# A change to a kernel

A Trainium2 kernel in raw Bass. Each change is traced through the code before it is run; then its result is given, and at the end why.

## The inputs

From the reference program:

~~~python
D_MODEL = 1024
BATCH = 1
SEQ = 1024
DEPTH = 1
DEC_BATCH = 8
DEC_SEQ = 4
PAST_LEN = 512
PAGE_SIZE = 128
NSA_HEADS = 8
NSA_KV_HEADS = 2
NSA_GROUP = NSA_HEADS // NSA_KV_HEADS
NSA_HEAD_DIM = 64
NSA_WIDTH = NSA_HEADS * NSA_HEAD_DIM
NSA_KV_WIDTH = NSA_KV_HEADS * NSA_HEAD_DIM
CMP_BLOCK = 32
CMP_STRIDE = 16
CMP_HIDDEN = 2 * NSA_HEAD_DIM
SEL_BLOCK = 64
SEL_TOPN = 16
WINDOW = 512
GLA_HEADS = 4
GLA_KEY_WIDTH = D_MODEL // 2
GLA_VAL_WIDTH = D_MODEL
GLA_DK = GLA_KEY_WIDTH // GLA_HEADS
GLA_DV = GLA_VAL_WIDTH // GLA_HEADS
GLA_GATE_RANK = 16
GLA_GATE_TAU = 16.0
GLA_CHUNK = 32
Q_BLOCK = 128
NORM_EPS = 1e-6
NEG_INF = -1e30
TINY = 1e-30
FORCE_BONUS = 1e4
IN_SIZES = (NSA_WIDTH, 6 * NSA_KV_WIDTH, 3 * NSA_HEADS, NSA_WIDTH, GLA_KEY_WIDTH, GLA_KEY_WIDTH, GLA_VAL_WIDTH, GLA_GATE_RANK, GLA_VAL_WIDTH, 2 * D_MODEL)
D_IN = NSA_WIDTH * 2 + 6 * NSA_KV_WIDTH + 3 * NSA_HEADS + 2 * GLA_KEY_WIDTH + 2 * GLA_VAL_WIDTH + GLA_GATE_RANK + 2 * D_MODEL
~~~

The reference program's inputs, by name, type and shape:

~~~text
x_prompt: float32 [1, 1024, 1024]
x_sample: float32 [8, 4, 1024]
cache_k_cmp: float32 [1, 40, 128, 2, 64]
cache_v_cmp: float32 [1, 40, 128, 2, 64]
cache_k_slc: float32 [1, 40, 128, 2, 64]
cache_v_slc: float32 [1, 40, 128, 2, 64]
cache_k_win: float32 [1, 8, 512, 2, 64]
cache_v_win: float32 [1, 8, 512, 2, 64]
state_gla: float32 [1, 8, 4, 128, 256]
page_table: int32 [8, 4]
norm_g: float32 [1, 1024]
w_in: float32 [1, 1024, 6952]
phi_k_pe: float32 [1, 32, 64]
phi_k_w1: float32 [1, 2048, 128]
phi_k_w2: float32 [1, 128, 64]
phi_v_pe: float32 [1, 32, 64]
phi_v_w1: float32 [1, 2048, 128]
phi_v_w2: float32 [1, 128, 64]
gla_alpha_up: float32 [1, 16, 512]
gla_alpha_b: float32 [1, 512]
gla_norm_g: float32 [1, 256]
w_branch_a: float32 [1, 512, 1024]
w_branch_b: float32 [1, 1024, 1024]
w_out: float32 [1, 1024, 1024]
final_norm_g: float32 [1024]
~~~

## The kernel

This version passes the check below. Parts that the changes do not touch are left out, as marked.

~~~python
from contextlib import ExitStack
import concourse.bass as bass
from concourse import mybir
F32 = mybir.dt.float32
FR = mybir.dt.float32r
I32 = mybir.dt.int32
ALU = mybir.AluOpType
ACT = mybir.ActivationFunctionType
AX = mybir.AxisListType.X
P = 128
D = 1024
KT = D // P
SEQ = 1024
PT = SEQ // P
DB, DS = 8, 4
ST = DB * DS
TILES = PT + 1
TOK = SEQ + ST
NF = TOK // 3
PAST, PAGE, NPAGES, NPOOL = 512, 128, 4, 40
H, G, R, HD = 8, 2, 4, 64
CB, CS = 32, 16
NCP = (SEQ - CB) // CS + 1
NCS = (PAST + DS - CB) // CS + 1
WIN = 512
GH, DK, DV = 4, 128, 256
RANK, TAU = 16, 16.0
CH = 32
EPS, BIG, TINY = 1e-6, 1e30, 1e-30
# ... lines 30 to 34 left out
def slope_of(r, g):
    return 2.0 ** -(R * g + r + 1)
def hybrid_step(nc, a, outs):
# ... lines 38 to 47 left out
    def sem(name):
        if name not in sem_names:
            sem_names[name] = spare.pop() if spare else ctx.enter_context(
                nc.semaphore(name if stage == 0 else f"{name}_{stage}"))
        return sem_names[name]
# ... lines 53 to 59 left out
    def at(name, shape, offset, dt=F32):
        return nc.alloc_sbuf_tensor_at(name, shape, dt, offset=SB0 + offset)
# ... lines 62 to 68 left out
    with ctx:
        ps = ctx.enter_context(nc.psum_tensor("ps", [P, 8, 512], F32))
        ident = at("ident", [P, P], 0)
# ... lines 72 to 80 left out
        RING = HH + 67584
# ... lines 82 to 84 left out
        REST = RING + 28672
# ... lines 86 to 88 left out
        NP = 44
# ... lines 90 to 106 left out
        NK = PAST + ST
# ... lines 108 to 123 left out
        tiles = [Tile("key", j, w_cols(w_in, C_KV + P * c)) for j, c in enumerate((0, 1, 2, 4, 3, 5))]
# ... lines 125 to 140 left out
        class Ring:
# ... lines 142 to 147 left out
            def start(self, eng, c):
                t = self.tiles[c]
                view = self.raw[:, c % self.nraw, 0:t.kt * t.m].rearrange("p (k c) -> p k c", c=t.m)
                for rows, col, n, src in t.parts:
                    eng.dma_start(view[rows, :, col:col + n], src).then_inc(sem(f"{self.of}w_loaded{c % self.nraw}"), 16)
# ... lines 153 to 163 left out
            def low(self, dve, c):
# ... lines 165 to 184 left out
        qT = at("qT", [P, R, TOK], REST)
        kT = at("kT", [P, 2, TOK], REST + 16896)
        vtok = at("vtok", [P, TILES, 256], REST + 25344)
# ... lines 188 to 210 left out
        w1 = at("w1", [P, 16, P], REST + 43008)
# ... lines 212 to 218 left out
        def w1_high(act, kv):
            act.wait_ge(sem("w1_loaded"), 16 * (kv + 1))
            for j in range(2):
                nc.scalar.activation(w1H[j][:, :, :], w1[:, 8 * j:8 * j + 8, :], ACT.Copy).then_inc(sem("w1_high"), 1)
        def bias_rows(dve, link, kv):
# ... lines 224 to 226 left out
            for s in range(16):
                col = pe2[:, kv, s:s + 1]
# ... lines 229 to 240 left out
        NU = 3 * NP
        unit = {"pe": 0, "act": 0, "dve": 0, "sp": 0}
# ... lines 243 to 254 left out
        def units(name, count):
            first = unit[name]
            unit[name] = min(NU, first + count)
            return range(first, unit[name])
        def pe_units(pe, count=1):
            for u in units("pe", count):
                c, n, t, bank = unit_of(u)
                if n == 0:
                    pe.wait_ge(sem("w_low"), c + 1)
                if u >= 2:
                    unit_out(pe, u - 2)
                ring.products(c, n, bank, hH, hL).then_inc(sem("u_done"), 1)
        def act_units(act, count=1):
            for u in units("act", count):
                c, n, t, bank = unit_of(u)
                act.wait_ge(sem("u_done"), u + 1)
                slot_stored(act, u)
                func = ACT.Sigmoid if t.kind in ("za", "zb", "ma", "mb") else ACT.Copy
                nc.scalar.activation(stg[:, u % NSTG, :], ps[:, bank, 0:NF], func,
                                     scale=DK ** -0.5 if t.kind == "gq" else 1.0).then_inc(sem("f_act"), 1)
                if n == 2 and c + 2 < NT:
                    ring.high(act, c + 2)
        def dve_units(dve, count=1):
            for u in units("dve", count):
                c, n, t, bank = unit_of(u)
                if t.kind in ("za", "zb"):
                    dve.wait_ge(sem("f_act"), u + 1)
                    z, x = stg[:, u % NSTG, :], ps[:, bank, 0:NF]
                    if t.kind == "za":
                        ins = nc.vector.tensor_tensor(z, x, z, ALU.mult)
                    else:
                        ins = nc.vector.scalar_tensor_tensor(out=z, in0=x, scalar=gn_col[:, t.i % 2:t.i % 2 + 1], in1=z,
                                                             op0=ALU.mult, op1=ALU.mult)
                    ins.then_inc(sem("f_dve"), 1)
                if n == 2 and c + 2 < NT:
                    ring.low(dve, c + 2)
        def sp_units(sp, count=1):
            for u in units("sp", count):
                c, n, t, bank = unit_of(u)
                if n == 0 and c + 3 < NT:
                    ring.load(sp, c + 3)
                unit_out(sp, u)
                sp.dma_start(p_spill[c - FIRST][:, NF * n:NF * n + NF], stg[:, u % NSTG, :])\
                    .then_inc(sem(f"p_stored{u % NSTG}"), 16)
# ... lines 299 to 306 left out
        def _(pe):
# ... lines 308 to 380 left out
        def _(pool):
            pool.memset(ssq, 1.0).then_inc(sem("consts"), 1)
            for m in (ident, tri):
                pool.memset(m[:, :], 0.0 if m is ident else 1.0).then_inc(sem("consts0"), 1)
# ... lines 385 to 400 left out
            for r in range(R):
                for g in range(G):
                    pool.memset(slope[:, G * r + g:G * r + g + 1], slope_of(r, g)).then_inc(sem("slopes"), 1)
# ... lines 404 to 419 left out
        def _(dve):
# ... lines 421 to 495 left out
        def _(act):
# ... lines 497 to 544 left out
            for c in range(FIRST):
                for t in keys_turned(c):
                    n = rows_of(t)
                    act.wait_ge(sem("tok_done"), t + 1)
                    nc.scalar.activation(vtok[0:n, t, :], ps[0:n, 7, 0:256], ACT.Copy).then_inc(sem("v_copied"), 1)
# ... lines 550 to 557 left out
                if t.kind == "q":
                    dst, scale = qT[:, t.i, :], qs_col[:, t.i:t.i + 1]
                else:
                    dst, scale = fm_tile(t.i), 1.0
                nc.scalar.activation(split3(dst), banks(c % 2, t.m), ACT.Copy, scale=scale).then_inc(sem("t_act"), 1)
# ... lines 563 to 572 left out
        def _(sp):
# ... lines 574 to 588 left out
            def store_tokens():
                for j, (pd, sd) in enumerate(((p_kc, s_kc), (p_vc, s_vc), (p_ks, s_ks), (p_kw, s_kw),
                                              (p_vs, s_vs), (p_vw, s_vw))):
                    src, col = (ktok, P * j) if j < 4 else (vtok, P * (j - 4))
# ... lines 593 to 632 left out
        def _(pe):
# ... lines 634 to 645 left out
            def hidden(st):
# ... lines 647 to 658 left out
                first = 0 if half == 0 else 4
# ... lines 660 to 709 left out
        def _(pool):
# ... lines 711 to 744 left out
        def _(dve):
# ... lines 746 to 804 left out
            for g in range(G):
                rows = slice(HD * g, HD * g + HD)
# ... lines 807 to 826 left out
            for g in range(G):
                rows = slice(HD * g, HD * g + NCP)
                c = slice(HD * g, HD * g + HD)
                nc.vector.tensor_copy(vc[rows, c], ps[rows, 1, c]).then_inc(sem("c2_copied"), 1)
# ... lines 831 to 834 left out
        def _(act):
# ... lines 836 to 851 left out
            def activations(st):
# ... lines 853 to 858 left out
                spans += [(ps[:, 0, P + 32 * NB * g:P + 32 * NB * g + 32 * NB].rearrange("p (b c) -> p b c", b=NB)
                           [:, :, 0:NCS], 128 + NS2 * g + NSH * half, NB) for g in range(G)]
                for src, c0, n in spans:
                    for i, func in enumerate((ACT.Identity, ACT.Sigmoid)):
                        dst = hid[:, i, c0:c0 + NCP] if n == 1 else \
                            hid[:, i, c0:c0 + NSH].rearrange("p (b c) -> p b c", b=NB)
                        nc.scalar.activation(dst, src, func, bias=cbias[:, kv:kv + 1]).then_inc(sem("hid_read"), 1)
# ... lines 866 to 869 left out
            act_units(act)
# ... lines 871 to 873 left out
            act_units(act)
            kX_high(1)
            activations(1)
            act_units(act)
            batches(2)
            w1_high(act, 1)
            act_units(act, 3)
            activations(2)
            batches(3)
            act_units(act)
# ... lines 884 to 886 left out
            act_units(act, 3)
        @block.sync
        def _(sp):
# ... lines 890 to 892 left out
            sp.dma_start(grow, gate_spill.rearrange("(q b) x t c -> (b x t) q c", q=2)).then_inc(sem("grow_loaded"), 16)
            sp_units(sp, 6)
            sp.wait_ge(sem("hid_done"), 2)
            load_w1(sp, 1)
            sp_units(sp, 12)
# ... lines 898 to 907 stand in the diff
        cdist = at("cdist", [P, 2, 512], REST + 96288)
        tmp = at("tmp", [P, 2, 512], REST + 96288)
# ... lines 910 to 920 stand in the diff
        ZU = [(0, 2), (1, 2)] + [(gp, br) for gp in range(2) for br in range(2)]
        PU = [(gp, br) for gp, br in ZU if br < 2]
        def fetch_pages(eng, n, which, dst):
            gp, br = PU[n]
# ... lines 925 to 928 left out
            for b in range(NB):
                B = NB * gp + b
                if br == 0:
                    ins = eng.indirect_dma_start(
                        dst[:, b, :], None, a[f"cache_{which}_slc"].rearrange("o n (s j) g d -> (o n s) (j g d)", j=4),
                        bass.IndirectOffsetOnAxis(ap=idx[:, B:B + 1], axis=0))
                else:
# ... lines 936 to 957 stand in the diff
        def _(pe):
            def cmp_scores(i):
                if i >= 2:
                    pe.wait_ge(sem("cmp_scored"), i - 1)
                for r in range(R):
                    mm = nc.tensor.matmul(ps[:, i % 2, P * r:P * r + P], qT[:, r, P * i:P * i + P],
                                          kc[:, r, :, :].rearrange("p g c -> p (g c)"), start=True, stop=True)
                mm.then_inc(sem("cmp_qk"), 1)
            def cmp_turn(i):
# ... lines 967 to 969 left out
                for r in range(R):
                    mm = nc.tensor.transpose(ps[:, 4 + i % 2, P * r:P * r + P], cP[:, i % 2, P * r:P * r + P],
                                             ident[:, :])
                mm.then_inc(sem("cmp_T"), 1)
            def cmp_values(i):
# ... lines 975 to 977 left out
                nc.tensor.matmul(ps[:, 6 + i % 2, :], vc[:, :], pPT[:, i % 2, 0, :], start=True, stop=True)\
# ... lines 979 to 981 left out
            pe_units(pe, 3)
            for i in range(PT + 1):
                if i < PT:
                    cmp_turn(i)
                if i + 2 < PT:
                    cmp_scores(i + 2)
# ... lines 988 to 1037 stand in the diff
                pe.wait_ge(sem("pT_act"), min(last_cut(4 * j + 3) + 2, ncut))
                for br in range(2):
                    for i in range(2):
                        col = P * (2 * br + i)
                        for g in range(G):
                            mm = nc.tensor.matmul(ps[HD * g:HD * g + HD, 4, col:col + P],
                                                  wcol[:, j % 2, g, br, i:i + 1].to_broadcast([P, HD]), ident[:, :],
# ... lines 1045 to 1061 stand in the diff
        def _(pool):
            link = linker(pool, "pool_link")
            for s in cleared:
                pool.sem_clear(s)
            nc.gpsimd.memset(aupR[:, :], 0.0).then_inc(sem("aup_zero"), 1)
            for i in range(PT):
# ... lines 1068 to 1073 left out
                nc.gpsimd.affine_select(out=v, in_=v, compare_op=ALU.is_ge, fill=BIG, base=P * i - (CB - 1),
# ... lines 1075 to 1078 left out
            bs, bw = dist[:, 0:SEQ], dist[:, SEQ:SEQ + P]
            link(nc.gpsimd.iota(bs, pattern=[[-1, SEQ]], base=SEQ - P, channel_multiplier=1,
                                allow_small_or_imprecise_dtypes=True))
            link(nc.gpsimd.affine_select(out=bw, in_=bs[:, SEQ - P - WIN:SEQ - WIN], compare_op=ALU.is_gt,
                                         fill=BIG, base=0, pattern=[[1, P]], channel_multiplier=-1))
            nc.gpsimd.affine_select(out=bs[:, SEQ - P:SEQ], in_=bs[:, SEQ - P:SEQ], compare_op=ALU.is_ge,
                                    fill=BIG, base=0, pattern=[[-1, P]], channel_multiplier=1)\
                .then_inc(sem("dist_ready"), 1)
            def add(j):
# ... lines 1088 to 1090 left out
                pool.wait_ge(sem("O_out"), j + 1)
                link(nc.gpsimd.tensor_tensor(t[:, 0:2 * P], t[:, 0:2 * P], t[:, 2 * P:4 * P], ALU.add))
                nc.gpsimd.tensor_tensor(o, o, t[:, 0:2 * P], ALU.add).then_inc(sem("o_added"), 1)
            pool.wait_ge(sem("cmp_out"), PT)
            for j in range(4 * R - 2):
                add(j)
            pool.wait_ge(sem("w_low"), NT)
            fetch_pages(pool, 0, "k", raw[:, :, :].rearrange("p n (b c) -> p (n b) c", c=512))
            add(4 * R - 2)
            pool.wait_ge(sem("u_done"), NU)
# ... lines 1101 to 1103 left out
        def _(dve):
# ... lines 1105 to 1108 left out
            def cmp_score(i):
# ... lines 1110 to 1114 left out
                nc.vector.tensor_tensor(t, ps[:, i % 2, :], cdist[:, i % 2, :], ALU.add).then_inc(sem("cmp_scored"), 1)
# ... lines 1116 to 1122 left out
            def cmp_weights(i):
# ... lines 1124 to 1131 left out
                link(nc.vector.tensor_reduce(l, v8(e), AX, ALU.add))
                link(nc.vector.tensor_scalar(l, l, TINY, None, ALU.max))
                link(nc.vector.reciprocal(l, l))
                link(nc.vector.tensor_tensor(rg(l), rg(l), gate[:, i, 0:8].rearrange("p (g r) -> p r g", g=G), ALU.mult))
                if i >= 2:
                    dve.wait_ge(sem("cmp_T"), i - 1)
# ... lines 1138 to 1140 left out
            cmp_weights(0)
            cmp_weights(1)
            dve_units(dve, 3)
            for i in range(PT):
                if i + 2 < PT:
# ... lines 1146 to 1176 stand in the diff
                    dve.wait_ge(sem("w_spread"), j - 1)
                dve.wait_ge(sem("probs"), 8 * j + 8)
                for g in range(G):
                    l, w = lcol[:, j % 2, g, :, :], wcol[:, j % 2, g, :, :]
                    link(nc.vector.tensor_scalar(w, l, TINY, None, ALU.max))
                    link(nc.vector.reciprocal(w, w))
                    ins = nc.vector.tensor_tensor(w, w, gate[:, 2 * ip:2 * ip + 2, 8 + R * g + r:24:8].rearrange(
                        "p i b -> p b i"), ALU.mult)
                    if g == 0:
                        link(ins)
                ins.then_inc(sem("w_ready"), 1)
            def drain(j):
                dve.wait_ge(sem("w_copied"), j + 1)
                dve.wait_ge(sem("av_done"), last_cut(4 * j + 3) + 1)
                nc.vector.tensor_tensor(tmp[:, j % 2, :], tmp[:, j % 2, :], ps[:, 6 + j % 2, :], ALU.mult)\
                    .then_inc(sem("O_out"), 1)
            def decode_queries():
                dve.wait_ge(sem("Qb_zero"), 1)
                for r in range(R):
                    for g in range(G):
                        rows = slice(HD * g, HD * g + HD)
                        c0 = DS * R * g + DS * r
                        nc.vector.tensor_scalar(Qb[rows, :, c0:c0 + DS],
                                                qT[rows, r, SEQ:TOK].rearrange("p (b t) -> p b t", t=DS),
# ... lines 1201 to 1217 stand in the diff
        @block.scalar
        def _(act):
            copy = lambda dst, src: nc.scalar.activation(dst, src, ACT.Copy)
            def cmp_exp(i):
                act.wait_ge(sem("cmp_sub"), i + 1)
                if i >= 2:
                    act.wait_ge(sem("cmp_probs"), i - 1)
                nc.scalar.activation(cE[:, i % 2, :], cD[:, i % 2, :], ACT.Exp, scale=-1.0).then_inc(sem("cmp_exp"), 1)
            def cmp_copy(i):
                act.wait_ge(sem("cmp_T"), i + 1)
                if i >= 2:
                    act.wait_ge(sem("cmp_av"), i - 1)
                copy(pPT[:, i % 2, 0, :], ps[:, 4 + i % 2, :]).then_inc(sem("cmp_pT"), 1)
# ... lines 1231 to 1236 left out
            act_units(act, 3)
            for i in range(PT):
# ... lines 1239 to 1242 left out
                    cmp_store(i - 1)
                act_units(act)
            cmp_store(PT - 1)
            act_units(act)
            act.wait_ge(sem("aup_loaded"), 48)
# ... lines 1248 to 1280 stand in the diff
        @block.sync
        def _(sp):
            sp.wait_ge(sem("aup_zero"), 1)
# ... lines 1284 to 1290 stand in the diff
            sp.wait_ge(sem("o_added"), 4 * R)
        spare.extend(cleared)
        kp = [at("kp0", [P, 4, 512], RING), at("kp1", [P, 4, 512], HH)]
        kpT = at("kpT", [P, 2, NB, 512], HH + 24576)
        zbias = at("zbias", [P, 2, 2, NK], HH + 40960)
# ... lines 1296 to 1301 left out
        orow = at("orow", [P, 2, HD], 212064)
        w0, w1 = (zcol[:, c:c + 1] for c in (9, 10))
# ... lines 1304 to 1512 left out
        def gates_out(act, h):
# ... lines 1514 to 1518 left out
            if h < EARLY:
                for n in range(3):
                    act.wait_ge(sem("g_done"), 3 * h + n + 1)
                    nc.scalar.activation(zl[:, NF * n:NF * n + NF], ps[:, gate_bank(h, n), 0:NF], ACT.Identity,
                                         bias=ab_col[:, h:h + 1]).then_inc(sem("zl_part" if n < 2 else "zl_copied"), 1)
# ... lines 1524 to 1527 left out
        def log1p(act, h):
            act.wait_ge(sem("minus_abs"), h + 1)
            nc.scalar.activation(ls[:, :], ls[:, :], ACT.Exp).then_inc(sem("act_link"), 1)
            act.wait_ge(sem("act_link"), h + 1)
            nc.scalar.activation(ls[:, :], ls[:, :], ACT.Ln, bias=1.0).then_inc(sem("log1p_ready"), 1)
        def exps(act, h):
# ... lines 1534 to 1536 left out
            nc.scalar.activation(eb[:, :], bsum[:, :], ACT.Exp, scale=1.0 / TAU).then_inc(sem("from_act"), 1)
            nc.scalar.activation(e1[:, :], bsum[:, :], ACT.Exp, scale=-1.0 / TAU).then_inc(sem("from_act"), 1)
        def tail_exps(act, h):
            act.wait_ge(sem("to_act"), 2 * h + 2)
            nc.scalar.activation(ls[:, :], ls[:, :], ACT.Exp, scale=1.0 / TAU).then_inc(sem("from_act"), 1)
# ... lines 1542 to 1561 left out
        def _(pe):
# ... lines 1563 to 1575 left out
            def scores(u):
                gp, br = ZU[u]
                if br < 2:
                    u2 = PU.index(ZU[u])
                    pe.wait_ge(sem("kpT_copied"), NB * (u2 + 1))
                if u >= 1:
                    pe.wait_ge(sem("z_scored"), u)
                for b in range(NB):
                    rows = slice(32 * b, 32 * b + 32)
                    q = Qb[:, NB * gp + b, :]
                    if br == 2:
                        mm = nc.tensor.matmul(ps[rows, 0, 0:NCS], q, kcs[:, NB * gp + b, :], start=True, stop=True)
                    else:
                        nc.tensor.matmul(ps[rows, 0, 0:PAST], q, kpT[:, u2 % 2, b, :], start=True, stop=True)
                        mm = nc.tensor.matmul(ps[rows, 1, 0:ST], q, kT[:, br, SEQ:TOK], start=True, stop=True)
                mm.then_inc(sem("z_qk"), 1)
            def turn_probs(u):
# ... lines 1593 to 1597 left out
                if br == 2:
                    mm = nc.tensor.transpose(ps[0:NCS, 7, 0:P], zP[:, u % 2, 0:NCS], ident[:, :])
                else:
                    for j in range(4):
                        nc.tensor.transpose(ps[:, 7, P * j:P * j + P], zP[:, u % 2, P * j:P * j + P], ident[:, :])
                    mm = nc.tensor.transpose(ps[0:ST, 6, 2 * P:3 * P], zP[:, u % 2, PAST:NK], ident[:, :])
                mm.then_inc(sem("zPT_done"), 1)
            def values(u):
                gp, br = ZU[u]
                pe.wait_ge(sem("zPT_copied"), u + 1)
                if br == 2:
                    for b in range(NB):
                        rows = slice(32 * b, 32 * b + 32)
                        mm = nc.tensor.matmul(ps[rows, 6, 0:P], zPT[0:NCS, 0, rows], vcs[:, NB * gp + b, :],
                                              start=True, stop=True)
                else:
                    u2 = PU.index(ZU[u])
                    pe.wait_ge(sem(f"vp_loaded{u2 % 2}"), 16 * NB * (u2 // 2 + 1))
                    for j in range(5):
                        for b in range(NB):
                            rows = slice(32 * b, 32 * b + 32)
                            if j < 4:
                                mm = nc.tensor.matmul(ps[rows, 6, 0:P], zPT[:, j, rows],
                                                      vp[:, u2 % 2, b, P * j:P * j + P], start=(j == 0), stop=False)
                            else:
# ... lines 1623 to 1629 stand in the diff
            unit_out(pe, NU - 2)
            unit_out(pe, NU - 1)
            gates(pe, 0)
            pe.wait_ge(sem("O_out"), 4 * R)
            for u in range(len(ZU)):
# ... lines 1635 to 1637 left out
                if u + 1 < len(ZU):
                    scores(u + 1)
                values(u)
# ... lines 1641 to 1657 left out
        def _(pool):
# ... lines 1659 to 1663 left out
            link(nc.gpsimd.tensor_scalar(zx[:, :], zx[:, :], t_row, None, ALU.add))
            new = slice(PAST, NK)
# ... lines 1666 to 1687 left out
            link(nc.gpsimd.affine_select(out=tris[:, :].rearrange("p (b t) -> p b t", t=DS),
                                         in_=tris[:, :].rearrange("p (b t) -> p b t", t=DS), compare_op=ALU.is_ge,
                                         fill=0.0, base=0, pattern=[[-DS, DB], [0, DS]], channel_multiplier=1))
# ... lines 1691 to 1694 left out
            for n in range(2):
                pool.wait_ge(sem(f"p_stored{n}"), 16 * ((NU - n + NSTG - 1) // NSTG))
# ... lines 1697 to 1700 left out
        def _(dve):
            link = linker(dve, "dve_link")
            link(nc.vector.memset(orow[:, :, :], 0.0))
            def score(u):
                gp, br = ZU[u]
                nk = NCS if br == 2 else NK
                dve.wait_ge(sem("z_qk"), u + 1)
                if u >= 2:
                    dve.wait_ge(sem("z_probs"), u - 1)
                    dve.wait_ge(sem("z_bias"), u - 1)
                nc.vector.tensor_tensor_reduce(
                    zS[:, u % 2, 0:nk], ps[:, 0:2, :].rearrange("p a c -> p (a c)")[:, 0:nk],
                    zcb if br == 2 else zbias[:, gp, br, :], 1.0, 3e38, ALU.add, ALU.min, zmin[u % 2])\
                    .then_inc(sem("z_scored"), 1)
# ... lines 1715 to 1765 left out
            for n in range(NSTG):
                dve.wait_ge(sem(f"p_stored{n}"), 16 * ((NU - n + NSTG - 1) // NSTG))
# ... lines 1768 to 1772 left out
        def _(act):
            copy = lambda dst, src: nc.scalar.activation(dst, src, ACT.Copy)
            def probs(u):
                br = ZU[u][1]
                nk = NCS if br == 2 else NK
# ... lines 1778 to 1807 left out
        def _(sp):
            sp.dma_start(o_spill[:, R - 1, :], oTn[:, R - 1, :]).then_inc(sem("o_spilled"), 16)
            for n in range(NSTG):
                sp.wait_ge(sem(f"p_stored{n}"), 16 * ((NU - n + NSTG - 1) // NSTG))
# ... lines 1812 to 1820 left out
            for gp in range(2):
                sp.wait_ge(sem("z_out"), max(u for u, unit in enumerate(ZU) if unit[0] == gp) + 1)
# ... lines 1823 to 1825 left out
        def _(pe):
            def diagonal_products(h, t):
                i, bank, c0 = h % 2, t // 4, P * (t % 4)
                past = (Q0[i][:, t, :], Q1[i][:, t, :], qd[i][:, P * t + 3 * CH:P * t + P])
                for x in range(4):
                    rows = slice(CH * x, CH * x + CH)
# ... lines 1832 to 1835 left out
                for x in range(4):
                    rows = slice(CH * x, CH * x + CH)
# ... lines 1838 to 1841 left out
            def core(h):
                i = h % 2
                last = h + 1 == GH
# ... lines 1845 to 1916 left out
                for q in range(2):
                    for x in range(4):
                        rows = slice(32 * x, 32 * x + ST)
# ... lines 1920 to 2000 left out
        def _(pool):
# ... lines 2002 to 2023 left out
            for f in range(KT):
                pool.wait_ge(sem("mix_low"), f + 1)
                nc.gpsimd.tensor_copy(mixS[:, f, 0:ST], mixL[f][:, SEQ:TOK].bitcast(F32)).then_inc(sem("mixS_ready"), 1)
        @block.vector
        def _(dve):
# ... lines 2029 to 2053 left out
            def sample_states(h):
                dve.wait_ge(sem("su_done"), h + 1)
                for b in range(DB):
                    s = state_of(h)[:, b, :]
                    nc.vector.scalar_tensor_tensor(out=s, in0=s,
                                                   scalar=ebs[:, h % 2, DS * b + DS - 1:DS * b + DS],
                                                   in1=ps[:, (3, 4, 5, 7)[b % 4], DV * (b // 4):DV * (b // 4) + DV],
                                                   op0=ALU.mult, op1=ALU.add).then_inc(sem("sS_ready"), 1)
# ... lines 2062 to 2169 left out
            for f in range(KT):
# ... lines 2171 to 2176 left out
                nc.vector.tensor_tensor(x, x, ta[f][:, :], ALU.add).then_inc(sem("mixed"), 1)
# ... lines 2178 to 2187 left out
            def y_add(n):
# ... lines 2189 to 2193 left out
                if order[n] == PT:
                    dve.wait_ge(sem("y_moved"), 1)
                    link(nc.vector.tensor_tensor(y, ps[0:m, b:b + 2, :].rearrange("p a c -> p (a c)"), x, ALU.add))
                    nc.vector.tensor_tensor(y, y, ysum[:, :], ALU.add).then_inc(sem("y_added"), 1)
# ... lines 2198 to 2204 left out
                nc.vector.tensor_tensor(y[:, 0:512], ps[:, b, :], x[:, 0:512], ALU.add).then_inc(sem("y_added"), 1)
# ... lines 2206 to 2209 left out
                nc.vector.tensor_tensor(y[:, 512:D], ps[:, b + 1, :], x[:, 512:D], ALU.add).then_inc(sem("y_added"), 1)
            def y_finish(n):
                m = rows_of(order[n])
                ss, r = fst[0:m, 2 * n:2 * n + 1], fst[0:m, 2 * n + 1:2 * n + 2]
                if n < TILES - 1:
                    dve.wait_ge(sem("y_squared"), n + 1)
                    nc.vector.tensor_scalar(r, ss, 1.0 / D, EPS, ALU.mult, ALU.add).then_inc(sem("y_var"), 1)
                else:
                    dve.wait_ge(sem("y_squared"), n + 2)
                    dve.wait_ge(sem("half_var"), 1)
                    nc.vector.scalar_tensor_tensor(out=r, in0=ss, scalar=1.0 / D, in1=fst[:, 20:21], op0=ALU.mult,
                                                   op1=ALU.add).then_inc(sem("y_var"), 1)
# ... lines 2222 to 2232 left out
        def _(act):
# ... lines 2234 to 2351 left out
        def _(sp):
# ... lines 2353 to 2357 left out
            for h in range(GH):
# ... lines 2359 to 2374 left out
                if h + 2 == GH:
                    sp.wait_ge(sem("elem_done"), GH)
                    for r in range(R):
                        sp.dma_start(oF[:, r, 0:SEQ], o_spill[:, r, :]).then_inc(sem(f"oF_loaded{r}"), 16)
# ... lines 2379 to 2473 left out
~~~

## The check

Each version is built for the chip and then run in the instruction-level simulator with its race detector on. The run must end, and the outputs must be finite and agree with the reference within bounds. A version can fail by a data race, a semaphore race, a deadlock, NaN or inf, wrong values, a read of memory that it has not written, or a refusal by the build. The simulator fills memory that was never written with NaN and refuses most reads of bytes that still belong to an earlier tile.

## Change 1, to the kernel above

~~~diff
--- before.py
+++ after.py
@@ -898,10 +898,10 @@
             sp.wait_ge(sem("grow_loaded"), 16)
         joined.close()
         cleared = retire()
-        NSP = 3
+        NBLK = 24
         NPT = 2
         oTn = at("oTn", [P, R, SEQ], REST + 34560)
-        sP = at("sP", [P, NSP, G, SEQ], REST + 50944)
+        sP = at("sP", [P, G, NBLK * P], REST + 50944)
         dist = at("dist", [P, SEQ + P], REST + 75520)
         stat = at("stat", [P, 96], REST + 80128)
         Qb = at("Qb", [P, DB, 32], REST + 80512)
@@ -910,11 +910,11 @@
         pPT = at("pPT", [P, NPT, G, 512], REST + 100384)
         aupR = at("aupR", [P, GH * DK], RING + 8192)
         aupS = at("aupS", [P, GH * DK], REST + 81600, FR)
-        cbuf = sP[:, :, :, :].rearrange("p n g c -> p (n g c)")[:, 0:4096].rearrange("p (k n c) -> p k n c", k=4, n=2)
+        cbuf = sP[:, :, :].rearrange("p g c -> p (g c)")[:, 0:4096].rearrange("p (k n c) -> p k n c", k=4, n=2)
         cS, cD, cE, cP = (cbuf[:, k, :, :] for k in range(4))
         mcmp = (stat[:, 0:8], stat[:, 8:16])
         lcmp = (stat[:, 16:24], stat[:, 24:32])
-        mcol = stat[:, 32:40]
+        mcol = stat[:, 32:48]
         lcol = stat[:, 48:64].rearrange("p (n g b i) -> p n g b i", n=2, g=G, b=2)
         wcol = stat[:, 64:80].rearrange("p (n g b i) -> p n g b i", n=2, g=G, b=2)
         vp = at("vp", [P, 2, 4, 512], HH + 8192)
@@ -936,22 +936,46 @@
                     ins = eng.dma_start(dst[:, b, :], a[f"cache_{which}_win"][0, B].rearrange("(p j) g d -> p (j g d)", j=4))
                 ins.then_inc(sem(f"{which}p_loaded{n % 2}"), 16)
         U = [(r, i, br) for r in range(R) for i in range(PT) for br in range(2)]
-        cuts, ncut = [], 0
-        for r, i, br in U:
-            if i < 4:
-                row = [(0, i + 1)]
-            else:
-                row = [(0, 4), (4, i - 3)] if br == 0 else [(0, 1), (1, 4)]
-            cuts.append([(ncut + j, c, w) for j, (c, w) in enumerate(row)])
-            ncut += len(row)
-        ahead = [(n, m, c, w) for n in range(len(U)) for m, c, w in cuts[n]]
+        blocks_of = [i + 1 if br == 0 else min(i + 1, 5) for r, i, br in U]
+        spot = [9, 0, 1, 22, 19, 16, 0, 4, 19, 14, 0, 19, 12, 0, 8, 0, 23, 5, 6, 8, 20, 0, 3, 7, 19, 0, 5, 19, 0, 7, 0, 19,
+                0, 1, 2, 4, 17, 21, 0, 4, 19, 0, 17, 5, 10, 19, 0, 19, 8, 0, 1, 9, 11, 21, 17, 0, 14, 6, 0, 19, 6, 0, 16, 0]
+        cuts, cut_of, fill = [[]], {}, 0
+        for n in range(len(U)):
+            c = 0
+            while c < blocks_of[n]:
+                if fill == 4:
+                    cuts.append([])
+                    fill = 0
+                w = min(blocks_of[n] - c, 4 - fill)
+                cuts[-1].append((n, c, w, fill))
+                for k in range(w):
+                    cut_of[n, c + k] = len(cuts) - 1
+                fill, c = fill + w, c + w
+        ncut = len(cuts)
+        parts, parts_to, last_part = [], [], {}
+        for m in range(ncut):
+            for n, c, w, f in cuts[m]:
+                edge = U[n][2] == 1 and blocks_of[n] == 5 and c == 0 and w > 1
+                for c1, w1, f1 in [(c, 1, f), (c + 1, w - 1, f + 1)] if edge else [(c, w, f)]:
+                    last_part[n] = len(parts)
+                    parts.append((n, m, c1, w1, f1))
+            parts_to.append(len(parts))
+        holder, free_at = [None] * NBLK, {}
+        for n in range(len(U)):
+            for k in range(blocks_of[n]):
+                free_at[n, k] = -1 if holder[spot[n] + k] is None else cut_of[holder[spot[n] + k]]
+            for k in range(blocks_of[n]):
+                holder[spot[n] + k] = (n, k)
+        UA = NU - 39
         LA = 3
         def last_cut(n):
-            return cuts[n][-1][0]
-        def closes(n):
-            return n >= 0 and n % 4 == 3
+            return cut_of[n, blocks_of[n] - 1]
+        def closed(m):
+            return [j for j in range(4 * R) if last_cut(4 * j + 3) == m]
         def spread_before(m):
             return sum(last_cut(4 * j + 3) + 1 < m for j in range(4 * R))
+        def units_at(m):
+            return UA * (m + 1) // ncut - UA * m // ncut
         joined = ExitStack()
         block = joined.enter_context(nc.Block())
         @block.tensor
@@ -988,50 +1012,56 @@
                 if i >= 1:
                     cmp_values(i - 1)
                 pe_units(pe)
-            def scores(n, m, c, w):
+            def first_key(n):
                 r, i, br = U[n]
-                k0 = 0 if br == 0 else max(0, i - WIN // P)
+                return 0 if br == 0 else max(0, i - WIN // P)
+            def scores(m):
                 if m == 0:
                     pe.wait_ge(sem("cmp_scored"), PT)
                 else:
-                    pe.wait_ge(sem("scored"), 2 * m)
-                for g in range(G):
-                    rows = slice(HD * g, HD * g + HD)
-                    mm = nc.tensor.matmul(ps[:, g, 0:P * w], qT[rows, r, P * i:P * i + P],
-                                          kT[rows, br, P * (k0 + c):P * (k0 + c + w)], start=True, stop=True)
+                    pe.wait_ge(sem("scored"), 2 * parts_to[m - 1])
+                for n, c, w, f in cuts[m]:
+                    r, i, br = U[n]
+                    k0 = first_key(n) + c
+                    for g in range(G):
+                        rows = slice(HD * g, HD * g + HD)
+                        mm = nc.tensor.matmul(ps[:, g, P * f:P * (f + w)], qT[rows, r, P * i:P * i + P],
+                                              kT[rows, br, P * k0:P * (k0 + w)], start=True, stop=True)
                 mm.then_inc(sem("qk_done"), 1)
-            def transposes(n, m, c, w):
+            def transposes(m):
                 if m == 0:
                     pe.wait_ge(sem("cmp_pT"), PT)
                 for g in range(G):
-                    pe.wait_ge(sem("probs"), 2 * n + g + 1)
+                    pe.wait_ge(sem("probs"), 2 * cuts[m][-1][0] + g + 1)
                     if m >= 1:
                         pe.wait_ge(sem(("pT_act", "pT_dve")[g]), m)
-                    if g == 0 and n >= 4:
+                    if g == 0 and spread_before(m):
                         pe.wait_ge(sem("w_copied"), spread_before(m))
-                    for k in range(w):
-                        mm = nc.tensor.transpose(ps[:, 4 + g, P * k:P * k + P],
-                                                 sP[:, n % NSP, g, P * (c + k):P * (c + k) + P], ident[:, :])
+                    for n, c, w, f in cuts[m]:
+                        for k in range(w):
+                            b = spot[n] + c + k
+                            mm = nc.tensor.transpose(ps[:, 4 + g, P * (f + k):P * (f + k) + P],
+                                                     sP[:, g, P * b:P * b + P], ident[:, :])
                     mm.then_inc(sem("pT_ready"), 1)
-            def values(n, m, c, w):
-                r, i, br = U[n]
-                k0 = 0 if br == 0 else max(0, i - WIN // P)
-                j = n // 4
-                col = P * (2 * br + i % 2)
+            def values(m):
                 if m == 0:
                     pe.wait_ge(sem("cmp_out"), PT)
-                if n % 4 == 0 and c == 0 and j >= 2:
-                    pe.wait_ge(sem("O_out"), j - 1)
                 pe.wait_ge(sem("pT_act"), m + 1)
                 pe.wait_ge(sem("pT_dve"), m + 1)
-                for k in range(w):
-                    first = c + k == 0
-                    last = m == last_cut(n) and k == w - 1
-                    for g in range(G):
-                        mm = nc.tensor.matmul(
-                            ps[HD * g:HD * g + HD, 6 + j % 2, col:col + P],
-                            vtok[:, k0 + c + k, P * br + HD * g:P * br + HD * g + HD],
-                            pPT[:, m % NPT, g, P * k:P * k + P], start=first, stop=last)
+                for n, c, w, f in cuts[m]:
+                    r, i, br = U[n]
+                    j = n // 4
+                    col = P * (2 * br + i % 2)
+                    if n % 4 == 0 and c == 0 and j >= 2:
+                        pe.wait_ge(sem("O_out"), j - 1)
+                    for k in range(w):
+                        key = first_key(n) + c + k
+                        for g in range(G):
+                            mm = nc.tensor.matmul(
+                                ps[HD * g:HD * g + HD, 6 + j % 2, col:col + P],
+                                vtok[:, key, P * br + HD * g:P * br + HD * g + HD],
+                                pPT[:, m % NPT, g, P * (f + k):P * (f + k) + P],
+                                start=c + k == 0, stop=c + k == blocks_of[n] - 1)
                 mm.then_inc(sem("av_done"), 1)
             def spread(j):
                 pe.wait_ge(sem("w_ready"), j + 1)
@@ -1045,17 +1075,17 @@
                                                   start=True, stop=True)
                 mm.then_inc(sem("w_spread"), 1)
             for m in range(LA):
-                scores(*ahead[m])
-            for n, m, c, w in ahead:
-                pe_units(pe)
-                transposes(n, m, c, w)
+                scores(m)
+            for m in range(ncut):
+                pe_units(pe, units_at(m))
+                transposes(m)
                 if m >= 1:
-                    values(*ahead[m - 1])
+                    values(m - 1)
                 if m + LA < ncut:
-                    scores(*ahead[m + LA])
-                if c == 0 and closes(n - 1):
-                    spread((n - 1) // 4)
-            values(*ahead[-1])
+                    scores(m + LA)
+                for j in closed(m - 1):
+                    spread(j)
+            values(ncut - 1)
             spread(4 * R - 1)
             pe_units(pe, NU)
         @block.gpsimd
@@ -1146,31 +1176,37 @@
                     cmp_score(i + 2)
                     cmp_weights(i + 2)
                 dve_units(dve)
-            def score(n, m, c, w):
-                r, i, br = U[n]
-                if n == 0:
-                    dve.wait_ge(sem("cmp_T"), PT)
-                    dve.wait_ge(sem("dist_ready"), 1)
-                if n >= NSP and c == 0:
-                    dve.wait_ge(sem("pT_ready"), 2 * (last_cut(n - NSP) + 1))
-                nk = cuts[n][-1][1] + cuts[n][-1][2]
-                dve.wait_ge(sem("qk_done"), m + 1)
-                b0 = SEQ if br == 1 and nk == 5 and c == 0 else SEQ - P * (nk - c)
-                for g in range(G):
-                    low = mcol[:, 2 * (n % 4) + g:2 * (n % 4) + g + 1]
-                    if c > 0:
-                        dve.wait_ge(sem("scored"), 2 * m + g - 1)
-                    nc.vector.tensor_tensor_reduce(
-                        sP[:, n % NSP, g, P * c:P * (c + w)], ps[:, g, 0:P * w],
-                        dist[:, b0:b0 + P * w], slope_of(r, g), 3e38 if c == 0 else low, ALU.add, ALU.min, low)\
-                        .then_inc(sem("scored"), 1)
-            def copies(n, m, c, w):
+            def score(m):
+                for p in range(parts_to[m - 1] if m else 0, parts_to[m]):
+                    n, _, c, w, f = parts[p]
+                    r, i, br = U[n]
+                    if p == 0:
+                        dve.wait_ge(sem("cmp_T"), PT)
+                        dve.wait_ge(sem("dist_ready"), 1)
+                    free = max(free_at[n, c + k] for k in range(w))
+                    if free >= 0:
+                        dve.wait_ge(sem("pT_ready"), 2 * (free + 1))
+                    if n >= 8 and c == 0:
+                        dve.wait_ge(sem("probs"), 2 * (n - 8) + 2)
+                    nk = blocks_of[n]
+                    dve.wait_ge(sem("qk_done"), m + 1)
+                    b0 = SEQ if br == 1 and nk == 5 and c == 0 else SEQ - P * (nk - c)
+                    for g in range(G):
+                        low = mcol[:, 2 * (n % 8) + g:2 * (n % 8) + g + 1]
+                        if c > 0:
+                            dve.wait_ge(sem("scored"), 2 * p + g - 1)
+                        nc.vector.tensor_tensor_reduce(
+                            sP[:, g, P * (spot[n] + c):P * (spot[n] + c + w)], ps[:, g, P * f:P * (f + w)],
+                            dist[:, b0:b0 + P * w], slope_of(r, g), 3e38 if c == 0 else low, ALU.add, ALU.min, low)\
+                            .then_inc(sem("scored"), 1)
+            def copies(m):
                 dve.wait_ge(sem("pT_ready"), 2 * m + 2)
                 if m >= NPT:
                     dve.wait_ge(sem("av_done"), m - NPT + 1)
+                w = cuts[m][-1][2] + cuts[m][-1][3]
                 nc.vector.tensor_copy(pPT[:, m % NPT, 1, 0:P * w], ps[:, 5, 0:P * w]).then_inc(sem("pT_dve"), 1)
-                if c == 0 and closes(n - 1):
-                    drain((n - 1) // 4)
+                for j in closed(m - 1):
+                    drain(j)
             def weigh(j):
                 r, ip = divmod(j, 4)
                 if j >= 2:
@@ -1201,17 +1237,19 @@
                                                 slope_of(r, g), None, ALU.mult).then_inc(sem("Qb_ready"), 1)
             dve_units(dve)
             for m in range(LA):
-                score(*ahead[m])
-            for n, m, c, w in ahead:
+                score(m)
+            for m in range(ncut):
+                dve_units(dve, units_at(m) - 1)
                 if m + LA < ncut:
-                    score(*ahead[m + LA])
-                if m == 12:
+                    score(m + LA)
+                if m == 9:
                     decode_queries()
                     dve.wait_ge(sem("aup_high"), 1)
                     nc.vector.tensor_tensor(aupS[0:64, :], aupR[0:64, :], aupS[0:64, :].bitcast(F32), ALU.subtract)
-                if c == 0 and closes(n):
-                    weigh(n // 4)
-                copies(n, m, c, w)
+                for j in range(4 * R):
+                    if cut_of[4 * j + 3, 0] == m:
+                        weigh(j)
+                copies(m)
                 dve_units(dve)
             drain(4 * R - 1)
             dve_units(dve, NU)
@@ -1248,33 +1286,35 @@
             copy(aupS[:, :], aupR[:, :]).then_inc(sem("aup_high"), 1)
             def probs(n):
                 r, i, br = U[n]
-                w = P * (cuts[n][-1][1] + cuts[n][-1][2])
+                w = P * blocks_of[n]
                 j = n // 4
                 if n % 4 == 0 and j >= 2:
                     act.wait_ge(sem("w_ready"), j - 1)
-                act.wait_ge(sem("scored"), 2 * (last_cut(n) + 1))
+                act.wait_ge(sem("scored"), 2 * (last_part[n] + 1))
                 for g in range(G):
-                    p = sP[:, n % NSP, g, 0:w]
-                    nc.scalar.activation(p, p, ACT.Exp, bias=mcol[:, 2 * (n % 4) + g:2 * (n % 4) + g + 1], scale=-1.0,
+                    p = sP[:, g, P * spot[n]:P * spot[n] + w]
+                    nc.scalar.activation(p, p, ACT.Exp, bias=mcol[:, 2 * (n % 8) + g:2 * (n % 8) + g + 1], scale=-1.0,
                                          accum_out=lcol[:, j % 2, g, br, i % 2:i % 2 + 1]).then_inc(sem("probs"), 1)
-            def copies(n, m, c, w):
+            def copies(m):
                 act.wait_ge(sem("pT_ready"), 2 * m + 1)
                 if m >= NPT:
                     act.wait_ge(sem("av_done"), m - NPT + 1)
+                w = cuts[m][-1][2] + cuts[m][-1][3]
                 copy(pPT[:, m % NPT, 0, 0:P * w], ps[:, 4, 0:P * w]).then_inc(sem("pT_act"), 1)
-                if c == 0 and closes(n - 1):
-                    spread((n - 1) // 4)
+                for j in closed(m - 1):
+                    spread(j)
             def spread(j):
                 act.wait_ge(sem("w_spread"), j + 1)
                 if j >= 2:
                     act.wait_ge(sem("o_added"), j - 1)
                 copy(tmp[:, j % 2, :], ps[:, 4, :]).then_inc(sem("w_copied"), 1)
             rows = 0
-            for n, m, c, w in ahead:
+            for m in range(ncut):
                 while rows < len(U) and last_cut(rows) <= m + LA - 2:
                     probs(rows)
                     rows += 1
-                copies(n, m, c, w)
+                act_units(act, units_at(m) - 1)
+                copies(m)
                 act_units(act)
             spread(4 * R - 1)
             act_units(act, NU)
@@ -1284,7 +1324,7 @@
             for r0 in (0, 64, 96):
                 sp.dma_start(aupR[r0:r0 + RANK, :], a["gla_alpha_up"][0]).then_inc(sem("aup_loaded"), 16)
             for r in range(R - 1):
-                sp_units(sp, 43 + 24 * (r + 1) - unit["sp"])
+                sp_units(sp, 39 + UA * (last_cut(16 * r + 15) + 5) // ncut - unit["sp"])
                 sp.wait_ge(sem("o_added"), 4 * r + 4)
                 sp.dma_start(o_spill[:, r, :], oTn[:, r, :]).then_inc(sem("o_spilled"), 16)
             sp_units(sp, NU)
@@ -1623,7 +1663,7 @@
                                 mm = nc.tensor.matmul(ps[rows, 6, 0:P], zPT[0:ST, 4, rows],
                                                       vtok[0:ST, PT, P * br:P * br + P], start=False, stop=True)
                 mm.then_inc(sem("z_av"), 1)
-            pe.wait_ge(sem("scored"), 2 * ncut)
+            pe.wait_ge(sem("scored"), 2 * len(parts))
             scores(0)
             pe.wait_ge(sem("w_copied"), 4 * R)
             turn_pages(2)
~~~

### Trace

1. Hunks in order.
   - Allocation: `sP` becomes `[P, G, NBLK * P]`, `cbuf` is a view of it, and `mcol` grows to `stat[:, 32:48]`.
   - Schedule: `blocks_of`, `spot`, `cuts` (now lists of pieces over units), `parts`, `free_at`, `UA`, `closed` and `units_at`.
   - PE: `scores`, `transposes` and `values` take a cut `m`. Banks 0/1, 4/5 and 6/7; semaphores `qk_done`, `pT_ready`, `av_done`.
   - PE loop: runs over `range(ncut)`.
   - DVE: `score` and `copies`, with `scored`, `probs` and `pT_dve`; `weigh` and `decode_queries` move.
   - ACT: `probs`, `copies`, and the loop that feeds them.
   - SP: the unit count before `o_spill`.
   - Next block: `scored` is awaited at `2 * len(parts)`.

2. Sizes. The old `sP` took 3·2·1024·4 = 24576 bytes and the new one takes 2·24·128·4 = 24576. REST+50944+24576 = REST+75520, exactly where `dist` starts. `cbuf` needs 4096 of 6144 floats. `mcol` holds 16 columns, 32 to 47, and `lcol` starts at 48; the index 2·(n%8)+g reaches at most 15. These places are sound.

3. Build the cuts. Within one r, `blocks_of` is 1,1,2,2,3,3,4,4,5,5,6,5,7,5,8,5, which sums to 66. Four r give 264 blocks. Every cut is filled to 4, so `ncut` = 66 and the cut of global block x is x//4. Start blocks for r=0 are n0:0, n1:1, n2:2, n3:4, n4:6, n5:9, n6:12, n7:16, n8:20, n9:25, n10:30, n11:36, n12:41, n13:48, n14:53, n15:61. A unit can now begin mid-cut, so some units may span three cuts.

4. Does `spot` stay within 24? The tightest entries are 22+2, 19+5, 23+1, 21+3 and 16+8, all 24. No entry overruns.

5. Is a reused `sP` block written too early? `score` waits `pT_ready` ≥ 2·(free+1). First reuse: n6 at spot 0 in cut 3 covers blocks of n1 and n2, both cut 0, so the wait is 2. Middle: n8 at spot 19, cut 5, covers n4 and n3 with latest cut 2, so the wait is 6. Later: n14 c4 at block 12, cut 14, was n12's c0 in cut 10. PE issues `transposes(M-3)` before `scores(M)`, and DVE issues `copies(M-4)` before `score(M)`; each of these has free ≤ M−3. The wait covers both g transposes, so reads precede the overwrite there.

6. Is the `mcol` reuse ordered? `if n >= 8 and c == 0: dve.wait_ge(sem("probs"), 2 * (n - 8) + 2)` waits until both exps of unit n−8 have read the column. For c>0, `scored` ≥ 2p+g−1 covers the preceding part of the same g: part p−1 with g finishes at count 2(p−1)+g+1 = 2p+g−1. It closes.

7. Score banks 0/1: `scores(m)` waits `scored` ≥ 2·`parts_to[m-1]`, which is all DVE reads of cut m−1. `score` waits `qk_done` ≥ m+1, raised on the final matmul of the cut; the Trainium skill's TensorE page says matmuls complete in program order. Sound.

8. Now the ACT feed against the PE wait. PE in `transposes(m)`: `pe.wait_ge(sem("probs"), 2 * cuts[m][-1][0] + g + 1)`, that is, the last unit in the cut must have its exp done. An exp covers the whole unit (`w = P * blocks_of[n]`) and waits `scored` through `last_part[n]`. ACT issues it by `while rows < len(U) and last_cut(rows) <= m + LA - 2`, with LA = 3, so last_cut ≤ m+1, then calls `copies(m)`.

   Trip m=0: cut 0 holds n0, n1, n2 with last_cut(2)=0. Its probs are issued, and PE needs 5 of `probs` for g=0. Met. Trip m=1: cut 1 holds blocks 4..7, n3 and n4, with last_cut(4) = 8//4 = 2 ≤ 2. Met.

   Question: does any unit that is last in cut m end in cut m+2? That needs 1+4+1 blocks or more.

9. Test the long units. n10 starts at 30 (fill 2) with 6 blocks, 30..35, cuts 7 and 8: two cuts. n12 starts at 41 (fill 1) with 7 blocks, 41..47, cuts 10 and 11: two cuts. n14 starts at 53 (fill 1) with 8 blocks, 53..60: cut 13 holds 53..55, cut 14 holds 56..59, cut 15 holds 60. So `cuts[13]` is n13's c4 and n14's c0..2; `cuts[13][-1][0]` = 14 and last_cut(14) = 15.

10. Run m=13. ACT: n13 ends at block 52, cut 13, so it is issued; n14 has 15 ≤ 14, false, and the loop stops with rows=14. `probs` stands at most at 28. ACT then reaches `copies(13)`: `act.wait_ge(sem("pT_ready"), 2 * m + 1)`, that is 27. PE in `transposes(13)`, g=0, waits `probs` ≥ 2·14+1 = 29. After `transposes(12)` `pT_ready` is 26, and the 27th increment comes only after that wait. So PE waits for ACT's `probs(14)`, which ACT issues only at m=14, after `copies(13)`, which waits for PE. The only printed increment of `probs` is in ACT's `probs(n)`. The cycle has no exit.

11. Could the preceding `act_units(act, units_at(m) - 1)` alter this? It never calls `probs`. DVE is no help: it can score cuts 14 and 15 ahead, but `score(16)`, which comes before `copies(13)` there, waits `pT_ready` ≥ 28.

12. Is anything met before cut 13? Spreads before it: j=0 closes at cut 1, j=1 at cut 4, j=2 at cut 10. `weigh(2)` runs at m=9 (n11's first block 36) and waits `probs` ≥ 24; n11 ends in cut 10 ≤ 10, so it is issued at ACT trip 9. PE's `spread(j)` runs in trip last_cut+1 after waiting `pT_act` ≥ last_cut+2, so bank 4 has been copied out; the next `transposes` waits `w_copied` ≥ `spread_before(m)`, for example 1 at m=3. These hold. Lines 1231 to 1236 and similar left-out lines do not bear on the cycle.

13. Unit counts: UA = 93, and `units_at` gives 1 or 2, so `units_at(m) - 1` is 0 or 1 and is legal. The tail `scored` count 2·`len(parts)` equals the number of increments. No separate fault there.

14. Weighing: the stall at cut 13 is independent of timing, since both waits are on in-order queues and the counts are fixed. Nothing printed fails before it. The forecast is that PE stops at `probs` ≥ 29 and ACT at `pT_ready` ≥ 27, and the run does not end.

Verdict before the run: it deadlocks (chance of passing: 3 in 100).

### Result

The version deadlocked.

~~~text
DeadlockException: Deadlock detected!
simulate(): machine quiescent with 17 timeline(s) still parked — deadlock:
  core 0 I-10706: parked on SemWait { wait: SyncWait { sync_type: semaphore, id: 198, ant_name: Some("f_dve_1"), wait_mode: sem_ge_imm, wait_value: Some(10), wait_reg: None }, receive_overhead_ns: 0 }
  core 0 I-4514: parked on SemWait { wait: SyncWait { sync_type: semaphore, id: 189, ant_name: Some("probs_1"), wait_mode: sem_ge_imm, wait_value: Some(29), wait_reg: None }, receive_overhead_ns: 12 }
  core 0 I-8128: parked on SemWait { wait: SyncWait { sync_type: semaphore, id: 197, ant_name: Some("O_out_1"), wait_mode: sem_ge_imm, wait_value: Some(4), wait_reg: None }, receive_overhead_ns: 35 }
[cut]
~~~

## Trying a fix

Step 10 found it: I-4514, parked on `probs_1` at 29, is `transposes(13)` wanting the exp of unit 14, which ends in cut 15. The bound `m + LA - 2` stops at 14. The ACT loop must look one cut further, as units 28 and 30 also span three cuts.

~~~diff
--- before.py
+++ after.py
@@ -1311,5 +1311,5 @@
             rows = 0
             for m in range(ncut):
-                while rows < len(U) and last_cut(rows) <= m + LA - 2:
+                while rows < len(U) and last_cut(rows) <= m + LA - 1:
                     probs(rows)
                     rows += 1
~~~

Units span at most three cuts, so every exp wanted by `transposes(m)` is issued before `copies(m)`. The new risk is waiting for scores too soon, but DVE makes those of cut m+2 in trip m−1, before `copies(m-1)`. Recounting `spot` gives every reused block a last reader at least three cuts earlier, and `w_ready` comes from earlier trips. Left-out unit and slot code remains the main doubt. Chance of passing: 87 in 100.

The patched version passed the check.

The run confirms that the ACT bound was the fault and that the earlier exps run dry nowhere; the patched version was not run on a chip. The patch cures the fault and keeps the packing. The new bound also admits exps that `transposes(m)` does not need: `copies(m)` now also queues behind exps of units that end in cut m+2 but start after cut m. "must look one cut further" is too strong: `transposes(m)` needs exps only through unit `cuts[m][-1][0]`. No other printed place needs mending.

## Why change 1 failed

The rule comes from the code's waits: an exp covers its unit's whole row, so before `copies(m)` ACT must have issued the exp of every unit that has a block in cut m, wherever that unit ends. The old code kept each unit's pieces in its own cuts, at most two per unit, so m+1 sufficed. A chip would hang on the same in-order queues (not run).

The trace in hindsight. The forecast was right, and for the true cause. Steps 8 to 10 decided it, and the message bears out the wait that step 10 names. Step 3's start blocks and step 9's three cuts for n14 recount correctly. Step 5's "Later" case recounts as well: spot[14] is 8, so c4 of n14 is at block 12 and is number 57, in cut 14; spot[12] is 12, and c0 of n12 is number 41, in cut 10. Its "free ≤ M−3" holds in all three of its cases (0 at M = 3, 2 at M = 5, 10 at M = 14), and the patched version passed with `spot` unchanged.

To carry over. When work is repacked so that a unit can span more groups than before, recheck every look-ahead test in the feeding engine against the longest span, by running the consumer's wait at the first group that only partly holds such a unit.
